# A change to a kernel

A Trainium2 kernel in raw Bass. Each change is traced through the code before it is run; then its result is given, and at the end why.

## The inputs

From the reference program:

~~~python
D_MODEL = 2048
BATCH = 1
SEQ = 256
DEPTH = 1
DEC_BATCH = 8
DEC_SEQ = 4
PAST_LEN = 2048
PAGE_SIZE = 128
D_MIX = D_MODEL
D_MLSTM = D_MIX // 2
N_HEADS = 4
HEAD_DIM = D_MLSTM // N_HEADS
D_CONV = D_MIX - D_MLSTM
CONV_WIDTH = 31
D_FF = 5632
CHUNK = 64
EPS = 1e-6
FFN_RES = 0.5
D_IN = 4 * D_MLSTM + 2 * D_CONV + 2 * N_HEADS
kernel_name = "hymba_mlstm_conformerconv_macaron_step"
_drawn_inputs = setup_inputs
def setup_inputs(seed: int = 0) -> dict:
    key = jax.random.key(seed)
    ks = iter(jax.random.split(key, 40))
    nrm = lambda shape, s: jax.random.normal(next(ks), shape, jnp.float32) * s
    gain = lambda shape: 1.0 + nrm(shape, 0.05)
    Lr = DEPTH
    b_f = jnp.broadcast_to(jnp.linspace(3.0, 6.0, N_HEADS, dtype=jnp.float32), (Lr, N_HEADS)) + nrm((Lr, N_HEADS), 0.01)
    return {
        "x_prompt": nrm((BATCH, SEQ, D_MODEL), 1.0),
        "x_sample": nrm((DEC_BATCH, DEC_SEQ, D_MODEL), 1.0),
        "state_mlstm_C": nrm((Lr, DEC_BATCH, N_HEADS, HEAD_DIM, HEAD_DIM), 0.1),
        "state_mlstm_n": nrm((Lr, DEC_BATCH, N_HEADS, HEAD_DIM), 0.1),
        "state_mlstm_m": nrm((Lr, DEC_BATCH, N_HEADS), 1.0),
        "state_conv": nrm((Lr, DEC_BATCH, CONV_WIDTH - 1, D_CONV), 0.5),
        "g_ffn1_pre": gain((Lr, D_MODEL)),
        "w_ffn1_gate": nrm((Lr, D_MODEL, D_FF), D_MODEL ** -0.5),
        "w_ffn1_up": nrm((Lr, D_MODEL, D_FF), D_MODEL ** -0.5),
        "w_ffn1_down": nrm((Lr, D_FF, D_MODEL), D_FF ** -0.5),
        "g_ffn1_post": gain((Lr, D_MODEL)),
        "g_mix_pre": gain((Lr, D_MODEL)),
        "w_in": nrm((Lr, D_MODEL, D_IN), D_MODEL ** -0.5),
        "b_igate": nrm((Lr, N_HEADS), 0.1),
        "b_fgate": b_f,
        "w_dw": nrm((Lr, CONV_WIDTH, D_CONV), CONV_WIDTH ** -0.5),
        "b_dw": nrm((Lr, D_CONV), 0.02),
        "g_conv_ln": gain((Lr, D_CONV)),
        "b_conv_ln": nrm((Lr, D_CONV), 0.02),
        "w_out": nrm((Lr, D_MIX, D_MODEL), D_MIX ** -0.5),
        "g_mix_post": gain((Lr, D_MODEL)),
        "g_ffn2_pre": gain((Lr, D_MODEL)),
        "w_ffn2_gate": nrm((Lr, D_MODEL, D_FF), D_MODEL ** -0.5),
        "w_ffn2_up": nrm((Lr, D_MODEL, D_FF), D_MODEL ** -0.5),
        "w_ffn2_down": nrm((Lr, D_FF, D_MODEL), D_FF ** -0.5),
        "g_ffn2_post": gain((Lr, D_MODEL)),
    }
def setup_inputs(seed=0):
    import zlib
    import numpy as np
    out = dict(_drawn_inputs(seed))
    spreads = {}
    factors = {'b_dw': 3.473, 'b_conv_ln': 7.614, 'g_ffn2_post': 3.455}
    for name, (base, spread) in spreads.items():
        noise = np.random.default_rng([zlib.crc32(name.encode()), seed]).standard_normal(out[name].shape)
        drawn = base * np.exp(spread * noise) if base else spread * noise
        out[name] = __import__('jax').numpy.asarray(drawn.astype(out[name].dtype))
    for name, factor in factors.items():
        out[name] = (out[name] * factor).astype(out[name].dtype)
    return out
~~~

## The kernel

This version passes the check below. Parts that the changes do not touch are left out, as marked.

~~~python
from contextlib import ExitStack
import concourse.bass as bass
import concourse.mybir as mybir
import numpy as np
F32 = mybir.dt.float32
F32R = mybir.dt.float32r
ALU = mybir.AluOpType
ACT = mybir.ActivationFunctionType
AX_X = mybir.AxisListType.X
P = 128
D_MODEL = 2048
D_FF = 5632
SEQ = 256
NB, NT = 8, 4
NS = NB * NT
TOK = SEQ + NS
H, DH = 4, 256
# ... lines 18 to 23 left out
XC = D_MODEL // P
CC = D_CONV // P
CH = 8
# ... lines 27 to 34 left out
NEXT_SPLITS = {4: 5, 5: 8, 6: 10, 7: 12, 8: 14, 9: 15}
NEXT_LOW = {4: 7, 5: 9, 6: 11, 7: 13, 8: 15, 9: 16, 10: 16, 11: 16}
# ... lines 37 to 39 left out
BLOCKS = (0, P, TOK - P)
# ... lines 41 to 43 left out
FFN_PIECES = sum(UP_PIECES) + sum(DOWN_PIECES)
FFN_TILES = sum(2 * n + XC for n in FF_HALVES)
GATE_P, GATE_T = FFN_PIECES, FFN_TILES
HEAD_P, HEAD_T = GATE_P + XC // CH, GATE_T + 1
OUT_P, OUT_T = HEAD_P + H * HEAD_TILES * XC // CH, HEAD_T + H * HEAD_TILES
FFN2_P, FFN2_T = OUT_P + XC * XC // CH, OUT_T + XC
# ... lines 50 to 56 left out
R_BM, R_EM, R_GK, R_WI, ROWS = 0, TOK, 2 * TOK, 3 * TOK, 3 * TOK + NS
# ... lines 58 to 102 left out
        self.eng, self.sem, self.base, self.k, self.i, self.per = eng, sem, 0, 0, None, 0
# ... lines 104 to 112 left out
def hybrid_layer_kernel(nc, stream, x_in, vecs, gate_vec, c_in, n_in, conv_in,
                        y_out, cp_out, np_out, cs_out, ns_out, m_out, conv_out):
    with ExitStack() as ctx:
        def sb(name, shape, dt=F32):
            return ctx.enter_context(nc.sbuf_tensor(name, shape, dt))
        def sem(name):
            return ctx.enter_context(nc.semaphore(name))
        x = sb("x_res", [P, XC, TOK])
        xh = sb("xh", [P, XC, TOK], F32R)
# ... lines 122 to 126 left out
        ident = sb("ident", [P, P])
        rstd = sb("rstd", [P, TOK])
        rpost = sb("rpost", [P, TOK])
# ... lines 130 to 134 left out
        nfac = sb("nfac", [P, 4])
        sq = sb("sq", [P, 2, TOK])
        scr = sb("scr", [P, 7, TOK])
# ... lines 138 to 209 left out
        psum = ctx.enter_context(nc.psum_tensor("bank", [P, 8, 512], F32))
        bank = [psum[:, i, :] for i in range(8)]
# ... lines 212 to 219 left out
        tile_evicted = sem("tile_evicted")
        consts_ready = sem("consts_ready")
        x_hi, x_ready, x_new = sem("x_hi"), sem("x_ready"), sem("x_new")
        sq_ready, ssq_added, ssq_clear = sem("sq_ready"), sem("ssq_added"), sem("ssq_clear")
        xsq_ready, xsq_sum, t_ready = sem("xsq_ready"), sem("xsq_sum"), sem("t_ready")
        norm_sum, norm_sd = sem("norm_sum"), sem("norm_sd")
        norm_fac, norm_row, rstd_ready, rpost_ready = (sem("norm_fac"), sem("norm_row"), sem("rstd_ready"),
                                                       sem("rpost_ready"))
        y_scaled, y_new, y_pool, pool_t = sem("y_scaled"), sem("y_new"), sem("y_pool"), sem("pool_t")
# ... lines 229 to 253 left out
                                                       sem("cp_stored"))
        ln_sum, ln_cent, ln_sq, ln_pair, ln_sqsum = (sem("ln_sum"), sem("ln_cent"), sem("ln_sq"), sem("ln_pair"),
                                                     sem("ln_sqsum"))
# ... lines 257 to 262 stand in the diff
        block = ctx.enter_context(nc.Block())
        def gain(name, c):
            k = GAINS.index(name) * XC + c
            return vec[:, k:k + 1]
# ... lines 267 to 276 left out
        def four(ap):
            return ap.unsqueeze(2).broadcast_to([P, DC, P // NS, NS])
# ... lines 279 to 323 left out
        def _(pe):
            def tile_start(T, per, i):
                if i is None and T in SPARE_BANK:
                    return
                if i is not None or T >= 4:
                    pe.wait_ge(tile_evicted, at(T - 7 if i is None and T - 4 in SPARE_BANK else T - 3, per, i))
# ... lines 330 to 338 left out
            def project(T, g, tper, gper, i, between=None):
                tile_start(T, tper, i)
                for n in range(XC // CH):
                    piece_start(g + n, gper, i)
                    for j in range(CH):
                        k = n * CH + j
                        last = multiply(T, g + n, j, k, xh, xl, k == 0, k == XC - 1)
# ... lines 346 to 349 left out
            def project_first(T, g, x_from):
# ... lines 351 to 354 left out
                wl = [wlo[:, g % SLOTS, t * P:(t + 1) * P] for t in range(FIRST)]
                if x_from == 0:
                    pe.wait_ge(first_hi, 1)
                else:
                    piece_start(g, 0, None)
                pe.wait_ge(x_hi, x_from + 1)
                for t in range(FIRST):
                    pe.matmul(out[t], wh[t], xh[:, 0, :], start=True, stop=False)
                if x_from == 0:
                    pe.wait_ge(first_lo, 1)
                for t in range(FIRST):
                    pe.matmul(out[t], wl[t], xh[:, 0, :], start=False, stop=False)
                pe.wait_ge(x_ready, x_from + 1)
                for t in range(FIRST):
                    pe.matmul(out[t], wh[t], xl[:, 0, :], start=False, stop=False)
                if x_from == 0:
                    piece_start(g, 0, None)
                for f in range(FIRST, FIRST * XC):
# ... lines 373 to 376 left out
                    if t == 0:
                        pe.wait_ge(x_ready, x_from + k + 1)
                    last = multiply(T + t, g + n, j, k, xh, xl, k == 0, k == XC - 1)
# ... lines 380 to 386 left out
            def token_sums(src, first, last):
                for c, lo in enumerate(BLOCKS):
                    mm = pe.matmul(bank[4][:, c:c + 1], src[:, lo:lo + P], ones[:, 0:1],
                                   start=first and c == 0, stop=last, skip_group_check=True)
                if last:
                    mm.then_inc(norm_sum, 1)
            def post_norm(stage, banks):
                pe.wait_ge(ssq_added, SQ_BUFS + (XC - 1) * (stage + 1))
                token_sums(ssq, True, False)
                pe.wait_ge(sq_ready, XC * (stage + 1))
                token_sums(sq[:, 1, :], False, True)
# ... lines 398 to 406 stand in the diff
                    t, k = divmod(f, n_chunks)
                    kept = t == tiles - 1 and i is None
                    if k == 0 and not kept:
# ... lines 410 to 417 left out
            def ffn(g, T, h_from, x_from, sums):
                for half, n in enumerate(FF_HALVES):
# ... lines 420 to 440 left out
                    down(T + tiles * d, g + per * d, tiles, n, 0, 0, None, h_from, half)
                    T, g, h_from = T + XC, g + DOWN_PIECES[half], h_from + n
                return g, T
            pe.wait_ge(consts_ready, 1)
            keep_warm(9)
            ffn(0, 0, 0, 0, 1)
            post_norm(0, (4,))
            keep_warm(6)
            project_first(GATE_T, GATE_P, XC)
            def broadcast_rows(h):
                if h == 0:
                    pe.wait_ge(args_ready, 1)
                    pe.wait_ge(rows_ready, 5)
                    pe.wait_ge(tile_evicted, tile_of(0, "k1") + 1)
# ... lines 455 to 458 left out
                own = pick[:, h:h + 1].broadcast_to([P, P])
# ... lines 460 to 463 left out
                if h == 0:
                    I4 = ident[0:H, 0:H]
# ... lines 466 to 469 left out
                    for j in range(P // NS):
                        pe.matmul(bank[7][NS * j:NS * (j + 1), 16:20], rowc[:, SEQ:TOK], I4,
                                  start=True, stop=True, tile_position=(0, NS * j))
                        mm = pe.matmul(bank[7][NS * j:NS * (j + 1), 20:24], rows[:, R_GK + SEQ:R_GK + TOK], I4,
                                       start=True, stop=True, tile_position=(0, NS * j))
                    mm.then_inc(colT_done, 1)
            def to_token_major(h):
# ... lines 477 to 480 left out
                for j, src in enumerate((2, 1)):
                    for c in range(DC):
                        mm = pe.transpose(bank[7][:, (2 * j + c) * P:(2 * j + c + 1) * P],
                                          kv4[:, src - 1, c, :], ident[:, :])
                mm.then_inc(tr_done, 1)
                pe.wait_ge(bc_ready, 2 * h + 2)
                for b, src in ((5, 2), (6, 1)):
                    for t in range(2):
                        for c in range(DC):
                            mm = pe.transpose(bank[b][:, (2 * t + c) * P:(2 * t + c + 1) * P],
                                              qkvo[:, src, c, t * P:(t + 1) * P], ident[:, :])
                    mm.then_inc(tr_done, 1)
            def scores(h):
                pe.wait_ge(tile_evicted, tile_of(h, "q1") + 1)
# ... lines 495 to 500 left out
                for c in range(DC):
                    mm = pe.matmul(bank[7][:, SEQ + P:SEQ + P + NS], kv4[:, 0, c, :], q[:, c, SEQ:TOK],
                                   start=(c == 0), stop=(c == DC - 1))
                mm.then_inc(sc_done, 1)
            def query_memory(h):
# ... lines 506 to 510 left out
                for r in range(NB // Q_GROUP):
                    for c in range(DC):
                        for j in range(Q_GROUP):
                            mm = pe.matmul(bank[4][NS * j:NS * (j + 1), 0:DH], qw[:, c, r, :],
# ... lines 515 to 517 left out
                mm.then_inc(qc_done, 1)
# ... lines 519 to 538 left out
            def update_memory(h, b):
# ... lines 540 to 546 left out
                for c in range(DC):
                    if b < NB:
                        mm = pe.matmul(out[:, c * DH:(c + 1) * DH], k4[:, c * P:(c + 1) * P], vm[:, b, :],
                                       start=True, stop=True)
                    else:
                        for t in range(2):
                            mm = pe.matmul(out[:, c * DH:(c + 1) * DH], ktg[:, t, c * P:(c + 1) * P],
                                           vtok[:, t, :], start=(t == 0), stop=(t == 1))
                mm.then_inc(cu_done, 1)
# ... lines 556 to 639 left out
            def out_half(T, g, lo, i):
                piece_start(g, 8, i)
                for j in range(CH):
                    if lo:
# ... lines 644 to 647 left out
            with pe.Fori(1, XC // 4) as i:
                for q in range(4):
                    tile_start(OUT_T + q, 4, i)
                    out_half(OUT_T + q, OUT_P + q, False, i)
                for q in range(4):
                    out_half(OUT_T + q, OUT_P + 4 + q, True, i)
            post_norm(1, (4,))
            keep_warm(6)
            ffn(FFN2_P, FFN2_T, sum(FF_HALVES), 2 * XC, 3)
            post_norm(2, (4, 5))
        @block.scalar
        def _(act):
            def split_hi(g, per=0, i=None):
# ... lines 661 to 665 left out
                act.activation(whi[:, g % SLOTS, :], raw[:, g % SLOTS, :], ACT.Copy).then_inc(hi_ready, 1)
            def load_table(k, func):
                act.activation(warm[:, k:k + 1], ones[:, 0:1], func)
            def pre_root(k):
                act.wait_ge(norm_sum, k + 1)
                act.activation(scr[:, 6, :], bank[4][:, 0:TOK], ACT.Sqrt, scale=1.0 / D_MODEL, bias=eps[:, 0:1])\
                   .then_inc(norm_sd, 1)
            def post_root(k, factor):
# ... lines 674 to 686 stand in the diff
                    a, b = X_GROUPS[n]
                    act.dma_start(x[:, a:b, :], x_in[:, a:b, :]).then_inc(x_landed[n], 16)
                act.wait_ge(consts_ready, 1)
                load_table(0, ACT.Sqrt)
                def high(c):
                    group = [a <= c < b for a, b in X_GROUPS].index(True)
                    act.wait_ge(x_landed[group], 16)
                    act.activation(xh[:, c, :], x[:, c, :], ACT.Copy, scale=gain("g_ffn1_pre", c)).then_inc(x_hi, 1)
# ... lines 695 to 697 left out
                act.activation(whi[:, 0, 0:FIRST * P], raw[:, 0, 0:FIRST * P], ACT.Copy).then_inc(first_hi, 1)
                act.wait_ge(gain_landed, 16)
                act.wait_ge(x_hi, 1)
                high(1)
                act.wait_ge(landed[0], 16)
                act.activation(whi[:, 0, FIRST * P:PIECE], raw[:, 0, FIRST * P:PIECE], ACT.Copy).then_inc(hi_ready, 1)
# ... lines 704 to 713 left out
            def ffn(g, T, f_from, sq_from, norm_at):
                for half, n in enumerate(FF_HALVES):
                    def gate_up(i, T, f, k, before, after):
                        for p in before:
                            split_hi(p, 8, i)
                        act.wait_ge(tile_evicted, at(T + 1, 4, i))
                        if i is not None or f >= 1:
                            act.wait_ge(gated, at(f, 2, i))
                        act.activation(scr[:, 2, :], scr[:, f % 2, :], ACT.Sigmoid).then_inc(sig_ready, 1)
# ... lines 723 to 725 left out
                        act.activation(hh[:, k, :], scr[:, 4, :], ACT.Copy).then_inc(h_hi, 1)
# ... lines 727 to 744 left out
                    if half == 0:
                        with act.Fori(0, loops) as i:
                            down_body(g, T, tiles, n, per, i, half, 0, 0, norm_at)
                    else:
                        for i in range(loops):
                            d = tiles * i
                            down_body(g + per * i, T + d, tiles, n, per, None, half, sq_from, d, norm_at + 1)
                    T, g, f_from = T + XC, g + DOWN_PIECES[half], f_from + n
            def down_body(g, T, tiles, n, per, i, half, sq_from, d0, norm_at):
                t = 0
                for p in range(per):
                    split_hi(g + p + LOOK, per, i)
                    if (p + 1) * CH >= (t + 1) * n:
# ... lines 758 to 763 stand in the diff
                                src = y[:, c, :]
                            else:
                                act.wait_ge(piece_done, g + per)
# ... lines 767 to 769 left out
                            if norm_at == 5:
                                act.activation(y[:, c, :], src, ACT.Copy, scale=gain("g_ffn2_post", c))\
                                   .then_inc(y_scaled, 1)
                            elif c == XC - 1:
                                act.activation(y[:, c, :], src, ACT.Copy).then_inc(tile_evicted, 1)
# ... lines 775 to 783 left out
            def gate_logs():
# ... lines 785 to 787 left out
                act.activation(g_e, g_az, ACT.Exp, scale=-1.0).then_inc(e_ready, 1)
                act.wait_ge(e_ready, 1)
                act.activation(bank[4][0:H, 0:TOK], g_e, ACT.Ln, bias=ones[0:H, 0:1]).then_inc(ln_ready, 1)
            def gate_rows():
# ... lines 792 to 800 left out
                act.activation(rows_hi[:, :], rows[:, :], ACT.Copy).then_inc(rows_split_hi, 1)
                act.activation(rows2[HI_AT:HI_AT + H, :], rows[:, :], ACT.Copy).then_inc(rows_split_hi, 1)
            def conv_part(h, c):
                if h == 0 and c == 9:
                    act.wait_ge(tile_evicted, tile_of(0, "b1") + 1)
                    act.activation(scr[:, 2:4, :], scr[:, 5:7, :], ACT.Sigmoid).then_inc(sigb_ready, 2)
                if h and c in (4, 8):
                    j = int(c > 4)
                    act.wait_ge(tile_evicted, tile_of(h, f"b{j}") + 1)
                    act.wait_ge(u_ready, 2 * h + j)
                    act.activation(scr[:, 2, :], scr[:, 1, :], ACT.Sigmoid).then_inc(sigb_ready, 1)
# ... lines 812 to 818 left out
            def head_part(h, k):
# ... lines 820 to 843 left out
                if k == 8:
                    act.wait_ge(tile_evicted, tile_of(h, "v1") + 1)
# ... lines 846 to 851 left out
                if k == 10:
# ... lines 853 to 860 left out
                    act.activation(k4[:, :], bank[7][:, DH:2 * DH], ACT.Copy).then_inc(dec_hi, 1)
                if k == 11:
                    act.wait_ge(tr_done, 3 * h + 3)
                    act.activation(vtok[:, :, :].rearrange("p t e -> p (t e)"), bank[5][:, :], ACT.Copy)
                    for t in range(2):
                        last = act.activation(ktg[:, t, :], bank[6][:, t * DH:(t + 1) * DH], ACT.Copy,
                                              scale=col[:, 2 + t, h:h + 1])
# ... lines 868 to 874 left out
                if k == 15:
# ... lines 876 to 878 left out
                    act.activation(scr[:, 4, :], bank[7][:, 0:TOK], ACT.Abs).then_inc(den_ready, 1)
# ... lines 880 to 883 left out
            def gate_part(h, o):
                if o in (2, 4):
                    e = o // 2 - 1
                    act.wait_ge(tile_evicted, tile_of(h, f"o{e}") + 1)
                    if h:
                        act.wait_ge(hm_ready, 2 * h)
                    act.activation(qkvo[:, 3, e, :], scr[:, 3, :], ACT.Sigmoid).then_inc(osig_ready, 1)
                if o in ((7, 7) if h == H - 1 else (5, 7)):
                    for e in (0, 1) if h == H - 1 else ((o - 5) // 2,):
                        act.wait_ge(hm_ready, 2 * h + e + 1)
                        act.activation(mh[:, h * DC + e, :], hm[:, e, :], ACT.Copy).then_inc(hm_hi, 1)
            def ln_part(p):
                if p == 90:
# ... lines 897 to 902 left out
                    act.activation(scr[:, 0, :], yc[:, 7, :], ACT.Square).then_inc(ln_sq, 1)
                if p == 93:
                    act.wait_ge(ln_var, 1)
                    act.activation(scr[:, 2, :], scr[:, 1, :], ACT.Sqrt).then_inc(ln_sd, 1)
# ... lines 907 to 912 left out
                if p in (97, 98):
# ... lines 914 to 916 left out
                    act.activation(xh[:, 4 * n:4 * n + 4, :], yc[:, 4 * n:4 * n + 4, :], ACT.Copy).then_inc(ln_hi, 1)
# ... lines 918 to 938 left out
            def out_squares(t, first, i):
                act.wait_ge(tile_evicted, at(OUT_T + t + 1, 4, i))
# ... lines 941 to 950 left out
                        out_squares(p - 4, False, i)
            for p in range(8):
                split_hi(OUT_P + p + LOOK, 8, XC // 4 - 1)
# ... lines 954 to 959 stand in the diff
            act.activation(sq[:, 1, :], last, ACT.Square).then_inc(sq_ready, 1)
# ... lines 961 to 967 stand in the diff
            post_root(5, 4.0)
            act.wait_ge(norm_row, 4)
            act.activation(rpost[:, :], bank[5][:, 0:TOK], ACT.Copy).then_inc(rpost_ready, 1)
        @block.vector
        def _(dve):
            chain = Chain(dve, dve_chain)
            link = chain.link
            def split_lo(g, per=0, i=None):
                if g >= PIECES or not dve_splits(g, i):
                    return
                dve.wait_ge(hi_ready, at(g + 1, per, i))
                dve.tensor_tensor(wlo[:, g % SLOTS, :], raw[:, g % SLOTS, :], whi[:, g % SLOTS, :].bitcast(F32),
                                  ALU.subtract).then_inc(lo_ready[g % SLOTS], 1)
            def pre_factor(k):
                dve.wait_ge(norm_sd, k + 1)
                dve.reciprocal(rstd[:, :], scr[:, 6, :]).then_inc(rstd_ready, 1)
            def post_factor(k):
                dve.wait_ge(norm_sd, k + 1)
                dve.reciprocal(nfac[:, 0:3], nsd[:, 0:3]).then_inc(norm_fac, 1)
            def x_lo(pre, c, n_x):
                dve.wait_ge(x_hi, n_x + c + 1)
                dve.scalar_tensor_tensor(out=xl[:, c, :], in0=x[:, c, :], scalar=gain(pre, c),
                                         in1=xh[:, c, :].bitcast(F32), op0=ALU.mult, op1=ALU.subtract)\
                   .then_inc(x_ready, 1)
            def first_operands():
# ... lines 993 to 996 left out
                dve.tensor_scalar(xh[:, 0, :], x[:, 0, :], gain("g_ffn1_pre", 0), None, ALU.mult).then_inc(x_hi, 1)
                dve.wait_ge(first_hi, 1)
                low(0, FIRST * P).then_inc(first_lo, 1)
                x_lo("g_ffn1_pre", 0, 0)
                x_lo("g_ffn1_pre", 1, 0)
                dve.wait_ge(hi_ready, 1)
                low(FIRST * P, PIECE).then_inc(lo_ready[0], 1)
                split_lo(1)
                for c in range(2, XC):
                    for p in START_SPLITS:
                        if START_SPLITS[p] == c:
                            split_lo(p)
                    x_lo("g_ffn1_pre", c, 0)
# ... lines 1010 to 1033 stand in the diff
            def last_residual():
                dve.wait_ge(norm_row, 3)
                dve.wait_ge(y_scaled, LAST_GROUPS[-1][1])
                for n, (a, b) in enumerate(LAST_GROUPS):
                    if n:
                        dve.wait_ge(y_new, n)
                    t = psum[:, 0:b - a, 0:TOK]
                    row = bank[4][:, 0:TOK].unsqueeze(1).broadcast_to([P, b - a, TOK])
                    link(dve.tensor_tensor(t, y[:, a:b, :], row, ALU.mult))
                    dve.tensor_tensor(x[:, a:b, :], t, x[:, a:b, :], ALU.add).then_inc(y_new, 1)
            def square_tree(k):
                dve.wait_ge(xsq_ready, k)
                n = XC // 2
                while n:
                    ins = dve.tensor_tensor(y[:, 0:n, :], y[:, 0:n, :], y[:, n:2 * n, :], ALU.add)
# ... lines 1049 to 1053 left out
            def evict_scaled(T, tper, i, out, k=None):
# ... lines 1055 to 1060 left out
                ins.then_inc(tile_evicted, 1)
                dve.wait_ge(tile_evicted, at(T + 1, tper, i))
            def ffn(g, T, f_from, norm_at):
                for half, n in enumerate(FF_HALVES):
                    def gate_up(i, T, f, k, done, before, between):
# ... lines 1066 to 1074 left out
                        dve.tensor_tensor(scr[:, 4, :], scr[:, 5 + f % 2, :], scr[:, 3, :], ALU.mult).then_inc(h_f32, 1)
# ... lines 1076 to 1078 left out
                    if half == 0:
                        pre_factor(norm_at)
                        split_lo(g + 14)
                        dve.wait_ge(rstd_ready, norm_at // 2 + 1)
# ... lines 1083 to 1099 left out
            def down_body(g, T, tiles, n, per, i, half, d0):
                t = 0
                for p in range(per):
                    split_lo(g + p + LOOK, per, i)
                    if (p + 1) * CH >= (t + 1) * n:
                        t += 1
                        if d0 + t == XC:
                            if half == 0:
                                dve.memset(mark[:, :], 0.0).then_inc(tile_evicted, 1)
# ... lines 1109 to 1116 left out
                        ins.then_inc(tile_evicted, 1)
            def evict(p):
# ... lines 1119 to 1127 left out
                elif kind[0] == "b":
                    if h:
                        dve.wait_ge(sigb_ready, 2 * h + j)
                    ins = dve.tensor_tensor(conv_b(h, j), src, rstd[:, :], ALU.mult)
                elif kind[0] == "k":
                    ins = dve.scalar_tensor_tensor(out=qkvo[:, 1, j, :], in0=src, scalar=DH ** -0.5, in1=rstd[:, :],
                                                   op0=ALU.mult, op1=ALU.mult)
                elif kind[0] == "v":
                    ins = dve.tensor_tensor(qkvo[:, 2, j, :], src, rstd[:, :], ALU.mult)
                elif kind[0] == "q":
                    ins = dve.tensor_tensor(qkvo[:, 0, j, :], src, rstd[:, :], ALU.mult)
                else:
                    if 2 * h + j:
                        dve.wait_ge(osig_ready, 2 * h + j)
                    ins = dve.tensor_tensor(scr[:, 3, :], src, rstd[:, :], ALU.mult)
                ins.then_inc(tile_evicted, 1)
            first_operands()
# ... lines 1145 to 1151 stand in the diff
            dve.wait_ge(pads_ready, 2)
            dve.tensor_copy(resets(igp), m0)
            dve.tensor_reduce(mask[:, :], mask4[:, :, :].rearrange("p j b -> p b j"), AX_X, ALU.add)\
               .then_inc(mask_ready, 1)
            dve.tensor_tensor(pick[:, :], ident[:, HI_AT:HI_AT + H], ident[:, LO_AT:LO_AT + H], ALU.add)
# ... lines 1157 to 1159 left out
            gates, raw_f, raw_i = bank[tile_bank(GATE_T)], bank[4][0:H, 0:TOK], bank[tile_bank(GATE_T)][0:H, 0:TOK]
            log_f, b_run = bank[4][0:H, 0:TOK], bank[tile_bank(GATE_T)][0:H, 0:PADT]
            bm_dec = bank[4][0:H, 0:NS].rearrange("h (b t) -> h b t", b=NB)
            link(dve.tensor_tensor(raw_f, gates[32:32 + H, 0:TOK], rstd[32:32 + H, :], ALU.mult))
            dve.tensor_scalar(g_f, raw_f, gv[:, 1:2], None, ALU.add).then_inc(gf_ready, 1)
            dve.tensor_tensor(raw_i, raw_i, rstd[0:H, :], ALU.mult).then_inc(tile_evicted, 1)
            dve.wait_ge(tile_evicted, GATE_T + 1)
# ... lines 1167 to 1184 left out
            dve.tensor_tensor(g_wi[:, 0:NS].rearrange("h (b t) -> h b t", b=NB), bm_dec,
                              m0.broadcast_to([H, NB, NT]), ALU.add).then_inc(args_ready, 1)
# ... lines 1187 to 1192 left out
            dve.tensor_reduce(turn[:, 0:1], ntmp[:, 0, :], AX_X, ALU.add).then_inc(turn_ready, 1)
# ... lines 1194 to 1207 left out
            def conv_decode(h):
                for j in range(2):
# ... lines 1210 to 1214 left out
                    dve.tensor_tensor(prod[:, :, :, :], windows, taps, ALU.mult).then_inc(prod_ready, 1)
                    dve.wait_ge(prod_ready, n + 1)
                    y_dec = yc[:, n, SEQ:TOK].rearrange("p (b t) -> p t b", t=NT)
                    dve.tensor_reduce(y_dec, prod[:, :, :, :], AX_X, ALU.add).then_inc(red_ready, 1)
# ... lines 1219 to 1237 left out
            def head_part(h, k):
# ... lines 1239 to 1258 left out
                if k == 12:
                    dve.wait_ge(tile_evicted, tile_of(h, "q1") + 1)
# ... lines 1261 to 1274 left out
                    dve.tensor_tensor(qwn[:, 0, :], qwn[:, 0, :], qwn[:, 1, :], ALU.add).then_inc(qw_ready, 1)
                if k == 13:
# ... lines 1277 to 1286 left out
                    dve.tensor_tensor(st[:, n:n + NS].rearrange("p (r j t) -> p r j t", j=Q_GROUP, t=NT),
                                      again[:, P:P + NS].rearrange("p (r j t) -> p r j t", j=Q_GROUP, t=NT),
                                      own, ALU.add).then_inc(st_ready, 1)
# ... lines 1290 to 1292 left out
                if k == (16 if late else 15):
                    dve.wait_ge(qc_done, h + 1)
                    dve.wait_ge(turn_ready, 2)
                    dve.scalar_tensor_tensor(out=qct[:, :], in0=bank[4][:, 0:DH], scalar=turn[:, 0:1], in1=vs[:, :],
                                             op0=ALU.mult, op1=ALU.add).then_inc(qc_evicted, 1)
                if k == 14 and not late:
                    new_normaliser(h)
                if k == 15:
                    dve.wait_ge(den_ready, h + 1)
                    link(dve.tensor_tensor(scr[:, 4, :], scr[:, 4, :], bc[:, R_EM:R_EM + TOK], ALU.max))
                    dve.reciprocal(scr[:, 4, :], scr[:, 4, :]).then_inc(rden_ready, 1)
                first = k - 16 - LATE[h]
                for b in ((0, 1, 2), (3, 4), (5, 6, 7), (8,))[first] if 0 <= first < 4 else ():
                    dve.wait_ge(cu_done, (NB + 1) * h + b + 1)
                    src = bank[4 if b % 2 else 7][:, :]
                    if b < NB:
                        Cb = C[:, b, :, :].rearrange("p c e -> p (c e)")
                        g_st = bc[:, R_WI + b * NT + NT - 1:R_WI + (b + 1) * NT]
                        dve.scalar_tensor_tensor(out=Cb, in0=Cb, scalar=g_st, in1=src, op0=ALU.mult,
                                                 op1=ALU.add).then_inc(cu_evicted, 1)
# ... lines 1313 to 1318 left out
            def new_normaliser(h):
# ... lines 1320 to 1326 left out
                dve.tensor_tensor(nns[:, h, :, :], ntmp[:, :, :], nred[:, :, :], ALU.add).then_inc(nn_ready, 1)
# ... lines 1328 to 1340 left out
            def ln_part(p):
# ... lines 1342 to 1349 left out
                if p == 91:
# ... lines 1351 to 1354 left out
                    dve.tensor_tensor(lnb[:, 0, :], lnb[:, 0, :], lnb[:, 1, :], ALU.add).then_inc(ln_pair, 1)
                if p == 93:
                    dve.wait_ge(ln_sqsum, 1)
                    dve.wait_ge(sigb_ready, 2 * H)
                    dve.tensor_scalar(scr[:, 1, :], mean, 1.0 / D_CONV, EPS, ALU.mult, ALU.add).then_inc(ln_var, 1)
                if p == 94:
                    dve.wait_ge(ln_sd, 1)
                    link(dve.reciprocal(mean, scr[:, 2, :]))
                    for c in range(CC):
                        dve.scalar_tensor_tensor(out=yc[:, c, :], in0=yc[:, c, :],
                                                 scalar=vec[:, V_GLN + c:V_GLN + c + 1], in1=mean,
                                                 op0=ALU.mult, op1=ALU.mult).then_inc(ln_t, 1)
                if p in (95, 96):
                    for c in range(4 * (p - 95), 4 * (p - 94)):
                        dve.wait_ge(ln_sig, c + 1)
                        sig = lnb[:, c, :] if c < 7 else scr[:, 0, :]
                        dve.scalar_tensor_tensor(out=yc[:, c, :], in0=yc[:, c, :],
                                                 scalar=vec[:, V_BLN + c:V_BLN + c + 1], in1=sig,
                                                 op0=ALU.add, op1=ALU.mult).then_inc(ln_silu, 1)
                if p in (97, 98):
                    n = p - 97
                    dve.wait_ge(ln_hi, n + 1)
                    dve.tensor_tensor(xh[:, CC + 4 * n:CC + 4 * n + 4, :], yc[:, 4 * n:4 * n + 4, :],
                                      xh[:, 4 * n:4 * n + 4, :].bitcast(F32), ALU.subtract).then_inc(conv_ready, 1)
# ... lines 1379 to 1388 left out
            def out_evict(t, i):
                dve.tensor_copy(y[:, at(t, 4, i), :], bank[(OUT_T + t) % 4][:, 0:TOK]).then_inc(tile_evicted, 1)
# ... lines 1391 to 1396 left out
            with dve.Fori(1, XC // 4 - 1) as i:
                for p in range(8):
                    split_lo(OUT_P + p + LOOK, 8, i)
# ... lines 1400 to 1402 left out
            for p in range(8):
                split_lo(OUT_P + p + LOOK, 8, XC // 4 - 1)
                if 4 <= p < 7:
# ... lines 1406 to 1412 stand in the diff
            ffn(FFN2_P, FFN2_T, sum(FF_HALVES), 4)
            post_factor(5)
            last_residual()
        @block.gpsimd
        def _(pool):
            def split_lo(g, per=0, i=None):
                if g >= PIECES or dve_splits(g, i):
                    return
                pool.wait_ge(hi_ready, at(g + 1, per, i))
                pool.tensor_tensor(wlo[:, g % SLOTS, :], raw[:, g % SLOTS, :], whi[:, g % SLOTS, :].bitcast(F32),
                                   ALU.subtract).then_inc(lo_ready[g % SLOTS], 1)
# ... lines 1424 to 1428 left out
            def add_sq(stage, t, per=0, i=None):
                pool.wait_ge(sq_ready, at(XC * stage + t + 1, per, i))
                pool.tensor_tensor(ssq[:, :], ssq[:, :], sq[:, t % 2, :], ALU.add).then_inc(ssq_added, 1)
                pool.wait_ge(ssq_added, at(SQ_BUFS + (XC - 1) * stage + t + 1, per, i))
            def ffn(g, T, f_from, stage, k):
                for half, n in enumerate(FF_HALVES):
# ... lines 1435 to 1460 left out
                    else:
                        for i in range(loops):
                            down_body(g + per * i, tiles, n, per, None, half, stage, tiles * i)
                    T, g, f_from = T + XC, g + DOWN_PIECES[half], f_from + n
            def down_body(g, tiles, n, per, i, half, stage, d0):
                t = 0
                for p in range(per):
                    split_lo(g + p + LOOK, per, i)
                    if (p + 1) * CH >= (t + 1) * n:
                        if half == 1 and d0 + t < XC - 1:
                            add_sq(stage, d0 + t)
                        t += 1
            pool.memset(ident[:, :], 0.0).then_inc(pool_chain, 1)
            pool.memset(ones[:, :], 1.0).then_inc(ssq_added, SQ_BUFS)
            pool.memset(eps[:, 0:1], EPS)
            pool.memset(eps[:, 1:2], 4.0 * EPS)
# ... lines 1477 to 1483 stand in the diff
            pool.memset(lfb[:, :], 0.0)
            pool.memset(lfm[:, :], -3.0e38)
# ... lines 1486 to 1514 left out
            def conv_part(h, c):
# ... lines 1516 to 1526 left out
                if c == TAPS_FROM[h] + -(-TAPS // TAP_PAIRS[h]) + 1:
                    for j in range(2):
                        pool.wait_ge(conv_done, 2 * h + j + 1)
                        pool.tensor_tensor(ysum[:, :], ysum[:, :], yc[:, 2 * h + j, :], ALU.add).then_inc(ysum_added, 1)
                        pool.wait_ge(ysum_added, 2 * h + j + 1)
            def head_part(h, k):
                if k == 8:
# ... lines 1534 to 1539 left out
                    pool.wait_ge(tile_evicted, tile_of(h, "k1") + 1)
# ... lines 1541 to 1550 left out
            def gate_part(h, o):
                if o in (3, 5):
# ... lines 1553 to 1555 left out
                    pool.tensor_tensor(qkvo[:, 3, e, :], qkvo[:, 3, e, :], scr[:, 4, :], ALU.mult).then_inc(ro_ready, 1)
# ... lines 1557 to 1573 left out
            with pool.Fori(1, XC // 4 - 1) as i:
                for p in range(8):
                    split_lo(OUT_P + p + LOOK, 8, i)
                    if p >= 4:
                        add_sq(1, p - 4, 4, i)
            for p in range(8):
# ... lines 1580 to 1593 stand in the diff
    flat = np.array(order).reshape(-1, CH, 2)
    out = chunks[flat[:, :, 1], :, flat[:, :, 0], :]
    return np.ascontiguousarray(out.transpose(0, 2, 1, 3)).reshape(len(flat), P, PIECE)
# ... lines 1597 to 1668 left out
~~~

## The check

Each version is built for the chip and then run in the instruction-level simulator with its race detector on. The run must end, and the outputs must be finite and agree with the reference within bounds. A version can fail by a data race, a semaphore race, a deadlock, NaN or inf, wrong values, a read of memory that it has not written, or a refusal by the build. The simulator fills memory that was never written with NaN and refuses most reads of bytes that still belong to an earlier tile.

## Change 1, to the kernel above

~~~diff
--- before.py
+++ after.py
@@ -257,6 +257,7 @@
         ln_var, ln_sd, ln_t, ln_sig, ln_silu, ln_hi, conv_ready = (
             sem("ln_var"), sem("ln_sd"), sem("ln_t"), sem("ln_sig"), sem("ln_silu"), sem("ln_hi"), sem("conv_ready"))
         out0_done = sem("out0_done")
+        old_first, y_second, x_second = sem("old_first"), sem("y_second"), sem("x_second")
         nn_ready = sem("nn_ready")
         cap_ready, cap_added = sem("cap_ready"), sem("cap_added")
         turn_ready, sums_ready = sem("turn_ready"), sem("sums_ready")
@@ -398,9 +399,8 @@
                 keep_warm(2)
                 pe.wait_ge(norm_fac, stage + 1)
                 for b in banks:
-                    for c, (lo, n) in enumerate(((0, P), (P, P), (2 * P, NS))):
-                        mm = pe.matmul(bank[b][:, lo:lo + n], nfac[:, c:c + 1].broadcast_to([P, P]),
-                                       ident[:, P - n:P], start=True, stop=True)
+                    for c, lo in enumerate(BLOCKS):
+                        mm = pe.transpose(bank[b][:, lo:lo + P], nfac[:, c:c + 1].broadcast_to([P, P]), ident[:, :])
                     mm.then_inc(norm_row, 1)
             def down(T, g, tiles, n_chunks, tper, gper, i, h_from, half):
                 for f in range(tiles * n_chunks):
@@ -674,13 +674,25 @@
                 act.wait_ge(norm_sum, k + 1)
                 act.activation(nsd[:, 0:3], bank[4][:, 0:3], ACT.Sqrt, scale=factor / D_MODEL,
                                bias=eps[:, int(factor > 1):int(factor > 1) + 1]).then_inc(norm_sd, 1)
-            def x_operands(g, pre, n_new, splits):
+            def early_operands(pre, post):
+                act.activation(scr[:, 0, :], x[:, 0, :], ACT.Copy, scale=gain(pre, 0)).then_inc(old_first, 1)
+                act.activation(y[:, 1, :], y[:, 1, :], ACT.Copy, scale=gain(post, 1)).then_inc(y_second, 1)
+            def x_operands(g, pre, stage, splits):
+                n_new, n_x = (XC - 1) * stage, XC * (stage + 1)
+                act.wait_ge(norm_row, stage + 1)
+                act.activation(rpost[:, :], bank[4][:, 0:TOK], ACT.Copy).then_inc(rpost_ready, 1)
                 for c in range(XC):
                     for p in splits:
                         if splits[p] == c:
                             split_hi(g + p)
-                    act.wait_ge(x_new, n_new + c + 1)
-                    act.activation(xh[:, c, :], x[:, c, :], ACT.Copy, scale=gain(pre, c)).then_inc(x_hi, 1)
+                    if c == 1:
+                        act.wait_ge(x_second, stage + 1)
+                    else:
+                        act.wait_ge(x_new, n_new + max(c, 1))
+                    if c == 1:
+                        act.wait_ge(x_hi, n_x + 1)
+                    if c:
+                        act.activation(xh[:, c, :], x[:, c, :], ACT.Copy, scale=gain(pre, c)).then_inc(x_hi, 1)
                     act.activation(y[:, c, :], x[:, c, :], ACT.Square).then_inc(xsq_ready, 1)
             def first_operands():
                 for n in range(2):
@@ -758,6 +770,8 @@
                         if half == 1:
                             c = d0 + t
                             if c == XC - 1:
+                                if norm_at == 1:
+                                    early_operands("g_mix_pre", "g_ffn1_post")
                                 load_table(norm_at, ACT.Sqrt)
                             if c < XC - 1:
                                 act.wait_ge(tile_evicted, T + t + 1)
@@ -954,6 +968,7 @@
                 if 4 <= p < 7:
                     out_squares(p - 4, False, XC // 4 - 1)
             last = bank[(OUT_T + XC - 1) % 4][:, 0:TOK]
+            early_operands("g_ffn2_pre", "g_mix_post")
             load_table(3, ACT.Sqrt)
             act.wait_ge(piece_done, FFN2_P)
             act.wait_ge(ssq_added, SQ_BUFS + XC - 1 + XC - 2)
@@ -961,7 +976,7 @@
             act.activation(y[:, XC - 1, :], last, ACT.Copy).then_inc(tile_evicted, 1)
             post_root(3, 1.0)
             split_hi(FFN2_P + 3)
-            x_operands(FFN2_P, "g_ffn2_pre", XC, NEXT_SPLITS)
+            x_operands(FFN2_P, "g_ffn2_pre", 1, NEXT_SPLITS)
             act.wait_ge(cs_stored, 16 * H)
             act.wait_ge(cp_stored, 16 * H)
             ffn(FFN2_P, FFN2_T, sum(FF_HALVES), 2 * (XC - 1), 4)
@@ -1010,24 +1025,32 @@
                 split_lo(10)
                 split_lo(11)
                 dve.wait_ge(vec_landed, 16)
-            def residual(g, stage, T, post, pre, n_x, n_new):
+            def residual(g, stage, T, post, pre):
+                n_x, n_new = XC * (stage + 1), (XC - 1) * stage
                 dve.wait_ge(norm_row, stage + 1)
-                for c in range(XC + 1):
-                    if c < XC:
-                        for p in NEXT_LOW:
-                            if NEXT_LOW[p] == c:
-                                split_lo(g + p)
-                        t = bank[6 + c % 2][:, 0:TOK]
-                        if c > 1:
-                            dve.wait_ge(x_new, n_new + c - 1)
-                        if c == XC - 1:
-                            dve.wait_ge(tile_evicted, T)
-                        dve.scalar_tensor_tensor(out=t, in0=y[:, c, :], scalar=gain(post, c), in1=bank[4][:, 0:TOK],
-                                                 op0=ALU.mult, op1=ALU.mult).then_inc(t_ready, 1)
-                        dve.wait_ge(t_ready, n_new + c + 1)
-                        dve.tensor_tensor(x[:, c, :], t, x[:, c, :], ALU.add).then_inc(x_new, 1)
-                    if c:
+                for m, c in enumerate((0,) + tuple(range(2, XC))):
+                    for p in NEXT_LOW:
+                        if NEXT_LOW[p] == c:
+                            split_lo(g + p)
+                    t = bank[6 + m % 2][:, 0:TOK]
+                    if m > 1:
+                        dve.wait_ge(x_new, n_new + m - 1)
+                    if c == XC - 1:
+                        dve.wait_ge(tile_evicted, T)
+                    dve.scalar_tensor_tensor(out=t, in0=y[:, c, :], scalar=gain(post, c), in1=bank[4][:, 0:TOK],
+                                             op0=ALU.mult, op1=ALU.mult).then_inc(t_ready, 1)
+                    dve.wait_ge(t_ready, n_new + m + 1)
+                    if c == 0:
+                        dve.wait_ge(old_first, stage + 1)
+                        dve.scalar_tensor_tensor(out=xh[:, 0, :], in0=t, scalar=gain(pre, 0), in1=scr[:, 0, :],
+                                                 op0=ALU.mult, op1=ALU.add).then_inc(x_hi, 1)
+                    dve.tensor_tensor(x[:, c, :], t, x[:, c, :], ALU.add).then_inc(x_new, 1)
+                    if c == 0:
+                        dve.wait_ge(x_new, n_new + 1)
+                        x_lo(pre, 0, n_x)
+                    else:
                         x_lo(pre, c - 1, n_x)
+                x_lo(pre, XC - 1, n_x)
                 for p in NEXT_LOW:
                     if NEXT_LOW[p] >= XC:
                         split_lo(g + p)
@@ -1145,7 +1168,7 @@
             square_tree(XC)
             ffn(0, 0, 0, 0)
             post_factor(1)
-            residual(GATE_P, 0, GATE_T, "g_ffn1_post", "g_mix_pre", XC, 0)
+            residual(GATE_P, 0, GATE_T, "g_ffn1_post", "g_mix_pre")
             square_tree(2 * XC)
             m0 = gv[:, 2:2 + NB].rearrange("h (b t) -> h b t", t=1)
             dve.wait_ge(small_landed, 32)
@@ -1406,7 +1429,7 @@
                     dve.wait_ge(piece_done, at(OUT_P + p + 1, 8, XC // 4 - 1))
                     out_evict(p - 4, XC // 4 - 1)
             post_factor(3)
-            residual(FFN2_P, 1, FFN2_T, "g_mix_post", "g_ffn2_pre", 2 * XC, XC)
+            residual(FFN2_P, 1, FFN2_T, "g_mix_post", "g_ffn2_pre")
             square_tree(3 * XC)
             dve.wait_ge(cs_stored, 16 * H)
             dve.wait_ge(cp_stored, 16 * H)
@@ -1477,7 +1500,14 @@
             pool.wait_ge(pool_chain, 1)
             pool.affine_select(out=ident[:, :], in_=ident[:, :], compare_op=ALU.not_equal, fill=1.0, base=0,
                                pattern=[[-1, P]], channel_multiplier=1).then_inc(consts_ready, 1)
+            def second_chunk(stage):
+                pool.wait_ge(rpost_ready, stage + 1)
+                pool.wait_ge(y_second, stage + 1)
+                pool.tensor_tensor(y[:, 1, :], y[:, 1, :], rpost[:, :], ALU.mult).then_inc(pool_t, 1)
+                pool.wait_ge(pool_t, stage + 1)
+                pool.tensor_tensor(x[:, 1, :], y[:, 1, :], x[:, 1, :], ALU.add).then_inc(x_second, 1)
             ffn(0, 0, 0, 0, 0)
+            second_chunk(0)
             split_lo(GATE_P + 3)
             pool.dma_start(gv[:, :], gate_vec).then_inc(small_landed, 16)
             pool.dma_start(n0[:, :, :, :], n_in).then_inc(small_landed, 16)
@@ -1580,14 +1610,15 @@
                 split_lo(OUT_P + p + LOOK, 8, XC // 4 - 1)
                 if 4 <= p < 7:
                     add_sq(1, p - 4, 4, XC // 4 - 1)
+            second_chunk(1)
             split_lo(FFN2_P + 3)
             ffn(FFN2_P, FFN2_T, sum(FF_HALVES), 2, 2)
-            pool.wait_ge(rpost_ready, 1)
+            pool.wait_ge(rpost_ready, 3)
             pool.wait_ge(y_scaled, XC)
             for n, (a, b) in enumerate(LAST_POOL):
                 row = rpost[:, :].unsqueeze(1).broadcast_to([P, b - a, TOK])
                 pool.tensor_tensor(y[:, a:b, :], y[:, a:b, :], row, ALU.mult).then_inc(pool_t, 1)
-                pool.wait_ge(pool_t, n + 1)
+                pool.wait_ge(pool_t, n + 3)
                 pool.tensor_tensor(x[:, a:b, :], y[:, a:b, :], x[:, a:b, :], ALU.add).then_inc(y_pool, 1)
 def _pieces(w, order):
     chunks = w.reshape(w.shape[0] // P, P, w.shape[1] // P, P)
~~~

### Trace

1. The diff, hunk by hunk.
 - Semaphores: adds `old_first`, `y_second`, `x_second`.
 - PE `post_norm`: three matmuls become three transposes over `BLOCKS` into `bank[b]`, reading `nfac` and `ident`.
 - ACT: new `early_operands` (`scr[:, 0, :]`, `y[:, 1, :]`). `x_operands` now copies `bank[4]` into `rpost`, leaves `xh` chunk 0 to DVE, and waits on `x_second`, `x_hi` and `x_new` with 15 counts per stage.
 - ACT: two calls of `early_operands`, and a new argument at the stage 1 call.
 - DVE `residual`: skips chunk 1, alternates `bank[6 + m % 2]`, writes `xh[:, 0, :]`.
 - DVE: two shorter calls.
 - Pool: `second_chunk` after ffn 0 and after the output loop. Final waits become `rpost_ready` 3 and `pool_t` n+3.

2. Transposes. `BLOCKS` is (0, 128, 160) with TOK = 288. `token_sums` forms column c from `src[:, lo:lo + P]` at the same offsets, so `nfac[j, 2]` belongs to token 160+j. A transpose of the broadcast column gives out[i, j] = nfac[j, c], at column lo+j. Columns 160 to 255 are written twice with the same value, both times by PE, whose writes land in issue order. Operands are all F32, as in the `kv4` transposes. The sums in columns 0 to 2 are consumed before `norm_fac`, for which PE waits. This closes.

3. `x_new` counts. The order is c = 0, 2, 3, ..., 15, so m runs 0 to 14: 15 increments a stage, and `n_new` = 0 then 15. ACT waits n_new+1 for c=0, n_new+2 for c=2 (m=1) and n_new+15 for c=15 (m=14). Each matches. A reused t bank at m=2 waits n_new+1, which follows the x add of m=0; that add follows the `xh` read of t on the same queue, and `x_lo(pre, 0, n_x)` has also waited for that `x_hi`. At m=14 the wait is n_new+13, the last user of bank 6 being m=12. This closes.

4. Can two engines' `x_hi` increments be confused? After the first operands the count is 16. DVE adds the 17th. ACT's first is at c=1, after `act.wait_ge(x_hi, n_x + 1)`, that is 17, and becomes the 18th. Hence PE's wait for 17 is met by DVE alone, and `x_lo(pre, 1, n_x)` waits for 18. Stage 1 starts at 32 and repeats the pattern. No ambiguity.

5. Can the three engines wait in a circle? DVE at c=2 stops in `x_lo(pre, 1)` until ACT does chunk 1. ACT waits `x_second`, set by Pool after `rpost_ready` and `y_second`. `y_second` is issued by ACT before the post-norm root, and `rpost_ready` needs only `norm_row`. ACT's c=0 square needs x_new n_new+1, which DVE gives before stopping. Splits: DVE asks for p=8 at c=15, and ACT makes it before c=14's own wait, after x_new n_new+13, already issued. p=9 is asked for after the loop. No `NEXT_LOW` value is 1, so skipping c=1 loses no split. Pool's delayed `split_lo(GATE_P + 3)` is not among what `second_chunk` needs. No cycle in the printed lines.

6. Chunk 0 data. `scr[:, 0, :]` holds old x times gain. In stage 0 it is written at c=15, after ACT waited for tile 14's eviction; all gate products precede those down tiles. In stage 1 the previous printed user is the `ln_silu` input, which precedes the output matmuls of the conv half. DVE waits `old_first`, then forms t·gain + scr, and only then overwrites `x[:, 0, :]`. `x_lo` subtracts the rounded `xh` from x·gain, so any rounding difference moves into `xl`. Values hold.

7. Chunk 1 data. ACT scales `y[:, 1, :]` by the post gain after its square was taken. Pool multiplies by `rpost`, waits `pool_t` 1 or 2, adds into `x[:, 1, :]` and sets `x_second`. ACT then overwrites `y[:, 1, :]` with the square, behind `x_second`. DVE's read of `x[:, 1, :]` follows ACT's `x_hi`. `rpost` is rewritten in stage 1 only after ACT has passed `x_second` of stage 0. The final `pool_t` waits become 3 onward after two earlier increments, and `rpost_ready` 3 is the third copy. Pool touches SBUF only, so its operands are legal. This closes.

8. Bank 4 after `norm_row`. PE calls `post_norm(0, (4,))` and `post_norm(1, (4,))`, so the factor row exists in bank 4 only. ACT does `act.wait_ge(norm_row, stage + 1)` and then `act.activation(rpost[:, :], bank[4][:, 0:TOK], ACT.Copy)`. DVE does `dve.wait_ge(norm_row, stage + 1)` and then reads `in1=bank[4][:, 0:TOK]` for m=0. Does anything put one read after the other? Both engines are released by the same increment.

9. Testing that question. DVE's m=0 product has no wait on `rpost_ready`; `old_first` is waited for after the product and was set before the root anyway. ACT's copy has no wait on `t_ready` or `x_new`; its first `x_new` wait stands after the copy. DVE's preceding `post_factor` and ACT's preceding `split_hi` order neither read against the other. DVE's later read at c=2 likewise comes before its first `x_hi` wait that depends on ACT. So a 288-column ACT read and DVE reads of the same bank, over all four quadrants, are unordered, in stage 0 and again in stage 1.

10. Are two reads a conflict? The Trainium skill's PSUM page counts ScalarE-read with VectorE-read on one bank and quadrant as a collision, with an error and mostly wrong data for the readers; PSUM is not arbitrated. The unchanged last stage is consistent with this: `post_norm(2, (4, 5))` makes a second copy of the row, DVE uses bank 4 and ACT copies `rpost` from `bank[5]` after `norm_row` 4. The new copy lacks that separation. Bytes and values would still agree in a detector that compares only accesses with a write among them.

11. Other bank users. DVE's t banks 6 and 7 are not read by ACT in this stretch. `tile_evicted` at c=15 keeps DVE off `y[:, 15, :]` until ACT's copy is done. The banks used by `keep_warm` and `project_first` stand in omitted lines; nothing is concluded from them.

12. Weighing. Counts, waits, operands and values close. The one open place is bank 4, read by ACT for `rpost` and by DVE for the residual with no order between them, first met in stage 0. The release by one increment makes overlap likely on every schedule. The forecast is a PSUM bank conflict; the doubt is whether the detector counts two reads.

Verdict before the run: it fails with a data race (chance of passing: 36 in 100).

### Result

The version failed with a data race.

~~~text
PsumBankConflict: PSUM bank conflict (core 0): Activation READ(bank) and the earlier DVE READ(bank) both use PSUM bank 4, partitions 0-31, and nothing orders them: the earlier instruction is DVE instruction #373 and engine Activation is only synchronized with DVE instructions through #372.
Prior Instruction I-11282 : DVE TensorScalarPtr wait:S[norm_row]>=1 out=[dt.float32@bank_set+3072:[[4096, 128], [1, 288]]] in=[dt.float32@y_52_set:[[4608, 128], [1, 288]], dt.float32@vec_set+16:[[368, 128], [1, 1]], dt.float32@bank_set+2048:[[4096, 128], [1, 288]]] op0=AluOpType.mult reverse0=False op1=AluOpType.mult reverse1=False apply_transpose=False is_tensor_scalar_addr=False is_scalar_tensor_tensor=True is_tensor_tensor_scan=False negate_second_output=False  update:S[t_ready]++1
Current Instruction I-9383 : ACT Activation wait:S[norm_row]>=1 out=[dt.float32@rpost_set:[[288, 128], [1, 288]]] in=[dt.float32@bank_set+2048:[[4096, 128], [1, 288]], 0, 1, 0] func=ActivationFunctionType.Copy  update:S[rpost_ready]++1
~~~

## Trying a fix

Steps 8 to 10 found this. The current instruction is ACT's `rpost` copy, the earlier one DVE #373, the first residual product; both wait only for `norm_row` 1. A repair must order the reads; waiting for `rpost_ready` in `residual` does so in both stages without another bank.

~~~diff
--- before.py
+++ after.py
@@ -1029,4 +1029,5 @@
                 n_x, n_new = XC * (stage + 1), (XC - 1) * stage
                 dve.wait_ge(norm_row, stage + 1)
+                dve.wait_ge(rpost_ready, stage + 1)
                 for m, c in enumerate((0,) + tuple(range(2, XC))):
                     for p in NEXT_LOW:
~~~

ACT's copy increments `rpost_ready` to 1 in stage 0 and 2 in stage 1, so every DVE read of bank 4 in `residual` now follows it. The copy stands before ACT's first wait for `x_new`, so no circle arises in the printed lines. The next increment comes after DVE's wait, through `x_new`. The remaining risk is another conflict hidden behind the first, among omitted bank or `scr` users. Chance of passing: 83 in 100.

The patched version passed the check.

The run confirms that ordering DVE behind ACT's copy is enough for the check; the patched version was not run on a chip. The patch cures the fault and keeps the whole change. It gives up the overlap of the `rpost` copy with DVE's first products, which is what the rule forbids. That a repair "must order the reads" is too strict: the last stage separates them by a second row in `bank[5]`, which would need at least new `norm_row` counts here.

## Why change 1 failed

Two engines that use one PSUM bank in the same quadrant of 32 partitions need an order between them, even when both only read. The check enforces this, and the Trainium skill's PSUM page counts a ScalarE read against a VectorE read in one bank and quadrant as a collision. Before the change, only DVE read the row in bank 4 in stages 0 and 1, and the last stage gave ACT its own row in `bank[5]`. If the two reads overlap on trn2, the run ends with an error and the readers mostly get wrong data.

The trace in hindsight. The forecast was right, and steps 8 to 10 decided it. Unsupported is step 12's "likely on every schedule": ACT may start its copy late, after DVE's first product. The missing order is certain; the overlap depends on timing. The result settles the doubt whether "the detector counts two reads": it does. Step 5 limits itself to "No cycle in the printed lines", and step 11 concludes nothing about the banks of `project_first`. The patched version keeps the three-engine hand-over of steps 3 to 7 and passed, so no deadlock or wrong value hid there in the simulator.

To carry over. When a change gives a second engine a read of a PSUM bank, look for a wait between the two readers even though nothing is written. A shared release is no order; a wait of one reader for the other, direct or through other engines, supplies it, and separate banks or quadrants make it unnecessary.
